# A change to a kernel

A Trainium2 kernel in Tile for eight cores. Each change is traced through the code before it is run; then its result is given, and at the end why.

## The inputs

From the reference program:

~~~python
D_MODEL = 1024
BATCH = 1
SEQ = 1024
DEPTH = 2
CHUNK = 64
N_MIXERS = 2
N_SB_LAYERS = (DEPTH + 1) // 2
N_CV_LAYERS = DEPTH // 2
SB_HEADS = 16
SB_HEAD_DIM = D_MODEL // SB_HEADS
Q_BLOCK = 128
CONV_WIDTH = 31
N_EXPERTS = 16
N_GROUPS = 4
EXPERTS_PER_GROUP = N_EXPERTS // N_GROUPS
TOP_K = 2
D_EXPERT = 512
EXPERT_BLOCK = 256
NORM_EPS = 1e-6
kernel_name = "hybrid_stickbreak_conformer_groupmoe"
_drawn_inputs = setup_float32
def setup_float32(seed: int = 0) -> dict:
    key = jax.random.key(0)
    ks = jax.random.split(key, 24)
    D, F, E = D_MODEL, D_EXPERT, N_EXPERTS
    nrm = lambda k, shape, s: jax.random.normal(k, shape, jnp.float32) * s
    return {
        "x": nrm(ks[0], (BATCH, SEQ, D), 1.0),
        "c": nrm(ks[1], (BATCH, D), 1.0),
        "norm1_g": 1.0 + nrm(ks[2], (DEPTH, D), 0.02),
        "norm2_g": 1.0 + nrm(ks[3], (DEPTH, D), 0.02),
        "w_ada": nrm(ks[4], (DEPTH, D, 6 * D), 0.5 * D ** -0.5),
        "b_ada": nrm(ks[5], (DEPTH, 6 * D), 0.02),
        "sb_w_qkv": nrm(ks[6], (N_SB_LAYERS, D, 3 * D), D ** -0.5),
        "sb_w_o": nrm(ks[7], (N_SB_LAYERS, D, D), D ** -0.5),
        "cv_w_in": nrm(ks[8], (N_CV_LAYERS, D, 2 * D), D ** -0.5),
        "cv_b_in": nrm(ks[9], (N_CV_LAYERS, 2 * D), 0.02),
        "cv_w_dw": nrm(ks[10], (N_CV_LAYERS, CONV_WIDTH, D), CONV_WIDTH ** -0.5),
        "cv_b_dw": nrm(ks[11], (N_CV_LAYERS, D), 0.02),
        "cv_ln_g": 1.0 + nrm(ks[12], (N_CV_LAYERS, D), 0.02),
        "cv_ln_b": nrm(ks[13], (N_CV_LAYERS, D), 0.02),
        "cv_w_out": nrm(ks[14], (N_CV_LAYERS, D, D), D ** -0.5),
        "cv_b_out": nrm(ks[15], (N_CV_LAYERS, D), 0.02),
        "w_router": nrm(ks[16], (D, E), D ** -0.5),
        "b_router": nrm(ks[17], (E,), 0.01),
        "moe_w_gate": nrm(ks[18], (DEPTH, E, D, F), D ** -0.5),
        "moe_w_up": nrm(ks[19], (DEPTH, E, D, F), D ** -0.5),
        "moe_w_down": nrm(ks[20], (DEPTH, E, F, D), F ** -0.5),
        "final_g": 1.0 + nrm(ks[21], (D,), 0.02),
    }
def setup_float32(seed=0):
    import zlib
    import numpy as np
    out = dict(_drawn_inputs(seed))
    spreads = {}
    factors = {'cv_b_in': 4.233,
     'cv_b_dw': 3.283,
     'cv_ln_g': 3.633,
     'cv_ln_b': 4.353,
     'cv_b_out': 3.555,
     'final_g': 2.75}
    for name, (base, spread) in spreads.items():
        noise = np.random.default_rng([zlib.crc32(name.encode()), seed]).standard_normal(out[name].shape)
        drawn = base * np.exp(spread * noise) if base else spread * noise
        out[name] = __import__('jax').numpy.asarray(drawn.astype(out[name].dtype))
    for name, factor in factors.items():
        out[name] = (out[name] * factor).astype(out[name].dtype)
    return out
def setup_inputs():
    return {k: jnp.asarray(v).astype(jnp.bfloat16) for k, v in setup_float32(0).items()}
~~~

## The kernel

This version passes the check below.

~~~python
from concourse import mybir, masks
import concourse.bass as bass
from concourse.kernels.custom_comms import mesh
BF = mybir.dt.bfloat16
F32 = mybir.dt.float32
A = mybir.ActivationFunctionType
OP = mybir.AluOpType
AX = mybir.AxisListType
G = [list(range(8))]
EPS = 1e-6
NEG = -1e30
def input_shard_spec():
    ax = ("core_a", "core_b", "hbm")
    return {
        "cv_w_dw": (None, None, ax),
        "cv_b_dw": (None, ax),
    }
def kernel(tc, ins, outs):
    nc = tc.nc
    pid = nc.partition_id()
    out = outs[0]
    V, S, GP, PE = nc.vector, nc.scalar, nc.gpsimd, nc.tensor
    def bc(ap, n):
        return ap.unsqueeze(len(ap.shape)).broadcast_to(list(ap.shape) + [n])
    def bck(ap, k):
        sh = list(ap.shape)
        return ap.unsqueeze(1).broadcast_to([sh[0], k] + sh[1:])
    with tc.sbuf_pool(name="cst", bufs=1) as cst, tc.psum_pool(name="ps", bufs=1) as pp:
        def big(name, shape=(128, 1024), dt=F32):
            return pp.tile(list(shape), dt, name=name, tag="big", bufs=3)
        def sm(name, shape=(128, 512), dt=F32):
            return pp.tile(list(shape), dt, name=name, tag="sm", bufs=2)
        ident = cst.tile([128, 128], BF, name="ident")
        masks.make_identity(nc, ident[:])
        identf = cst.tile([128, 128], F32, name="identf")
        V.tensor_copy(identf[:], ident[:])
        mhalf = cst.tile([128, 1], F32, name="mhalf")
        V.memset(mhalf[:], -0.5)
        ones = cst.tile([128, 128], BF, name="ones")
        V.memset(ones[:], 1.0)
        tri8 = cst.tile([128, 128], BF, name="tri8")
        V.memset(tri8[:], -8.0)
        GP.affine_select(out=tri8[:], in_=tri8[:], pattern=[[-1, 128]], compare_op=OP.is_ge, fill=0.0, base=0, channel_multiplier=1)
        negm = cst.tile([128, 128], BF, name="negm")
        V.memset(negm[:], NEG)
        GP.affine_select(out=negm[:], in_=negm[:], pattern=[[-1, 128]], compare_op=OP.is_ge, fill=0.0, base=0, channel_multiplier=1)
        tris = cst.tile([128, 128], BF, name="tris")
        V.memset(tris[:], 1.0)
        GP.affine_select(out=tris[:], in_=tris[:], pattern=[[1, 128]], compare_op=OP.is_gt, fill=0.0, base=0, channel_multiplier=-1)
        iota = cst.tile([128, 64], F32, name="iota")
        GP.iota(iota[:], pattern=[[1, 64]], base=0, channel_multiplier=0, allow_small_or_imprecise_dtypes=True)
        wz = cst.tile([128, 512], BF, name="wz")
        V.memset(wz[:], 0.0)
        def warm(n, dep=None, t=None):
            if t is None:
                t = big("warm", (128, 512))
            for i in range(n):
                m = PE.matmul(t[:], ident[:], wz[:], start=True, stop=True)
                if i == 0:
                    after(m, dep)
        cT = cst.tile([128, 8], BF, name="cT")
        nc.scalar.dma_start(out=cT[:], in_=ins["c"].rearrange("a (p k) -> p (a k)", k=8))
        pa_cm = tc.sbuf_pool(name="pa", bufs=1)
        pa = pa_cm.__enter__()
        xo = pa.tile([128, 1024], BF, name="xo")
        nc.sync.dma_start(out=xo[:], in_=ins["x"][0][bass.ds(pid * 128, 128), :])
        wav = ins["w_ada"].rearrange("l (p k) n -> l p k n", k=8)
        wa0 = pa.tile([128, 8, 256], BF, name="wa0")
        nc.sync.dma_start(out=wa0[:], in_=wav[0][:, :, bass.ds(pid * 256, 256)])
        rows1 = cst.tile([128, 128], BF, name="rows1")
        rows2 = cst.tile([128, 128], BF, name="rows2")
        V.memset(rows2[:], 0.0)
        nc.sync.dma_start(out=rows1[0:96, :], in_=ins["b_ada"].rearrange("l (b p) -> (l b) p", p=128))
        nc.sync.dma_start(out=rows1[96:112, :], in_=ins["norm1_g"].rearrange("l (b p) -> (l b) p", p=128))
        nc.sync.dma_start(out=rows1[112:128, :], in_=ins["norm2_g"].rearrange("l (b p) -> (l b) p", p=128))
        wq = pa.tile([128, 8, 3, 128], BF, name="wq")
        wqv = ins["sb_w_qkv"][0].rearrange("(k p) n -> p k n", p=128)
        for i in range(2):
            nc.sync.dma_start(out=wq[:, :, i, :], in_=wqv[:, :, bass.ds(pid * 128 + 1024 * i, 128)])
        wr = cst.tile([128, 8, 16], BF, name="wr")
        brb = cst.tile([128, 16], BF, name="brb")
        nc.sync.dma_start(out=rows2[0:8, :], in_=ins["cv_ln_g"].rearrange("l (b p) -> (l b) p", p=128))
        nc.sync.dma_start(out=rows2[8:16, :], in_=ins["cv_ln_b"].rearrange("l (b p) -> (l b) p", p=128))
        nc.sync.dma_start(out=rows2[16:24, :], in_=ins["cv_b_out"].rearrange("l (b p) -> (l b) p", p=128))
        nc.sync.dma_start(out=rows2[24:32, :], in_=ins["final_g"].rearrange("(b p) -> b p", p=128))
        nc.sync.dma_start(out=rows2[32:63, :], in_=ins["cv_w_dw"][0])
        nc.sync.dma_start(out=rows2[63:64, :], in_=ins["cv_b_dw"][:, :])
        nc.sync.dma_start(out=rows2[64:65, :], in_=ins["cv_b_in"][:, bass.ds(pid * 128, 128)])
        nc.sync.dma_start(out=rows2[65:66, :], in_=ins["cv_b_in"][:, bass.ds(pid * 128 + 1024, 128)])
        nc.sync.dma_start(out=wr[:], in_=ins["w_router"].rearrange("(k p) e -> p k e", p=128))
        nc.sync.dma_start(out=brb[:], in_=ins["b_router"][:].partition_broadcast(128))
        cf = cst.tile([128, 8], F32, name="cf")
        S.activation(cf[:], cT[:], A.Tanh, scale=0.5)
        V.tensor_scalar(cf[:], cf[:], 0.5, 0.5, OP.mult, OP.add)
        V.tensor_tensor(cf[:], cf[:], cT[:], OP.mult)
        ch = cst.tile([128, 8, 2], BF, name="ch")
        V.tensor_copy(ch[:, :, 0], cf[:])
        V.tensor_tensor(ch[:, :, 1], cf[:], ch[:, :, 0], OP.subtract)
        qA = [pa.tile([128, 1024], BF, name=f"qA{h}") for h in range(2)]
        kA = [pa.tile([128, 8, 128], BF, name=f"kA{h}") for h in range(2)]
        sel = pa.tile([128, 8, 8], BF, name="sel")
        V.memset(sel[:], 1.0)
        GP.affine_select(out=sel[:], in_=sel[:], pattern=[[1, 8], [-1, 8]], compare_op=OP.is_gt, fill=0.0, base=0, channel_multiplier=0)
        cH = [pa.tile([128, 8, 128], BF, name=f"cH{h}") for h in range(2)]
        for h in range(2):
            c0 = 64 - 64 * h
            V.memset(cH[h][:], 0.0)
            V.memset(qA[h][c0:c0 + 64], 0.0)
            for o in (c0, c0 + 32):
                V.tensor_scalar(kA[h][o:o + 32], ident[o:o + 32, o:o + 8].unsqueeze(2).broadcast_to([32, 8, 128]), -8.0, None, OP.mult)
        jk = pa.tile([128, 1024], BF, name="jk")
        ss = pa.tile([128, 1], F32, name="ss")
        S.activation(jk[:], xo[:], A.Square, scale=1.0 / 32, accum_out=ss[:])
        GP.tensor_scalar(ss[:], ss[:], EPS, None, OP.add)
        GP.tensor_tensor(ss[:], ss[:], mhalf[:], OP.pow)
        xn = pa.tile([128, 1024], BF, name="xn")
        V.tensor_scalar(xn[:], xo[:], ss[:], None, OP.mult)
        par1 = cst.tile([128, 128], F32, name="par1")
        par2 = cst.tile([128, 128], F32, name="par2")
        t = sm("prT", (128, 128), BF)
        PE.transpose(t[:], rows1[:], ident[:])
        V.tensor_copy(par1[:], t[:])
        b_ada = par1[:, 0:96].rearrange("p (l b) -> p l b", l=2)
        n1g = par1[:, 96:112].rearrange("p (l k) -> p l k", l=2)
        n2g = par1[:, 112:128].rearrange("p (l k) -> p l k", l=2)
        lng, lnb, bout, fing = par2[:, 0:8], par2[:, 8:16], par2[:, 16:24], par2[:, 24:32]
        wdw, bdw, bina, bing = par2[:, 32:63], par2[:, 63:64], par2[:, 64:65], par2[:, 65:66]
        wo = cst.tile([128, 8, 1024], BF, name="wo", tag="wo")
        wcin = cst.tile([128, 8, 2, 128], BF, name="wcin")
        wg = cst.tile([128, 2, 8, 512], BF, name="wg")
        wu = cst.tile([128, 2, 8, 512], BF, name="wu")
        wd = cst.tile([128, 2, 4, 1024], BF, name="wd")
        diag = cst.tile([128, 25, 128], BF, name="diag")
        def after(dma, ins_):
            if ins_ is None:
                return
            tc.add_manual_dep(dma.ins, ins_.ins.name, mybir.DependencyInfo(mybir.DependencyClass.Sync, mybir.DependencyReason.DATA), reason="load order")
        def load_moe(l, dep=None, es=(0, 1)):
            for e in es:
                after(nc.sync.dma_start(out=wg[:, e], in_=ins["moe_w_gate"][l][bass.ds(pid + 8 * e, 1)].rearrange("a (k p) f -> p (a k) f", p=128)), dep)
                after(nc.sync.dma_start(out=wu[:, e], in_=ins["moe_w_up"][l][bass.ds(pid + 8 * e, 1)].rearrange("a (k p) f -> p (a k) f", p=128)), dep)
                after(nc.sync.dma_start(out=wd[:, e], in_=ins["moe_w_down"][l][bass.ds(pid + 8 * e, 1)].rearrange("a (k p) f -> p (a k) f", p=128)), dep)
        mod = cst.tile([128, 2, 48], F32, name="mod")
        am = cst.tile([128, 2, 2, 8], F32, name="am")
        wrp = cst.tile([128, 2, 8, 16], F32, name="wrp")
        lbias = cst.tile([128, 2, 16], F32, name="lbias")
        xT = cst.tile([128, 8, 128], F32, name="xT")
        def ada(pm, mo, o, wa, n):
            for j in range(n):
                for k in range(8):
                    PE.matmul(pm[:, o + j, :], wa[:, k, j * 128:(j + 1) * 128], ch[:, k, :], start=(k == 0), stop=(k == 7))
            pms = pa.tile([128, n, 2], F32, name=f"pms{n}")
            V.tensor_copy(pms[:], pm[:, o:o + n])
            V.tensor_tensor(mo[:, o:o + n], pms[:, :, 0], pms[:, :, 1], OP.add)
        pm = sm("ada0", (128, 2, 2))
        mo0 = pa.tile([128, 2], F32, name="mo0")
        ada(pm, mo0, 0, wa0, 2)
        mg0 = pa.tile([128, 8, 2], F32, name="mg0")
        mesh.tile_mesh_allgather_device(tc, mg0[:], mo0[:], "R p f -> S p R f", replica_groups=G)
        xnp = [big(f"xnp{i}", (128, 4, 128), BF) for i in range(2)]
        for k in range(8):
            PE.transpose(xnp[k % 2][:, k // 2], xn[:, k * 128:(k + 1) * 128], ident[:])
        V.tensor_tensor(mod[:, 0, 0:16], mg0[:].rearrange("p r f -> p (r f)"), b_ada[:, 0, 0:16], OP.add)
        amop = V.scalar_tensor_tensor(am[:, 0, 0], mod[:, 0, 8:16], 1.0, n1g[:, 0], OP.add, OP.mult)
        howns = [pa.tile([128, 4, 128], BF, name=f"hown{i}") for i in range(2)]
        hT = [pa.tile([128, 8, 4, 128], BF, name=f"hT{i}") for i in range(2)]
        for hf in range(2):
            for k in range(4 * hf, 4 * hf + 4):
                if k % 2 == 0:
                    hlast = V.tensor_scalar(howns[0][:, k // 2], xnp[k % 2][:, k // 2], am[:, 0, 0, k:k + 1], mod[:, 0, k:k + 1], OP.mult, OP.add)
                else:
                    S.activation(howns[1][:, k // 2], xnp[k % 2][:, k // 2], A.Identity, scale=am[:, 0, 0, k:k + 1], bias=mod[:, 0, k:k + 1])
        for hf in range(2):
            mesh.tile_mesh_allgather_device(tc, hT[hf][:].rearrange("p r k t -> p r (k t)"), howns[hf][:].rearrange("p k t -> p (k t)"), "R p f -> S p R f", replica_groups=G, stream=f"h{hf}")
        t = big("xot", (128, 1024), BF)
        for k in range(8):
            PE.transpose(t[:, k * 128:(k + 1) * 128], xo[:, k * 128:(k + 1) * 128], ident[:])
        after(V.tensor_copy(xT[:], t[:].rearrange("p (k t) -> p k t", k=8)), hlast)
        t = sm("prT", (128, 128), BF)
        PE.transpose(t[:], rows2[:], ident[:])
        after(V.tensor_copy(par2[:], t[:]), hlast)
        wrf = cst.tile([128, 8, 16], F32, name="wrf")
        after(V.tensor_copy(wrf[:], wr[:]), hlast)
        br2 = cst.tile([128, 16], F32, name="br2")
        after(V.tensor_scalar(br2[:], brb[:], 2.0, None, OP.mult), hlast)
        iotab = cst.tile([128, 64], BF, name="iotab")
        V.tensor_copy(iotab[:], iota[:])
        onesf = cst.tile([1, 128], F32, name="onesf")
        V.memset(onesf[:], 1.0)
        for j in range(6, 31):
            after(V.tensor_scalar(diag[:, j - 6], ident[:], wdw[:, j:j + 1], 0.5, OP.mult, OP.mult), hlast)
        warm(12, amop)
        pqk = [big("pqk") for _ in range(2)]
        gate = None
        for hf in range(2):
            for i in range(2):
                for c in range(2):
                    for k in range(4):
                        mm = PE.matmul(pqk[i][:, c * 512:(c + 1) * 512], wq[:, 2 * k + hf, i, :], hT[hf][:, 4 * c:4 * c + 4, k], start=(hf == 0 and k == 0), stop=(hf == 1 and k == 3))
                        if gate is None:
                            gate = mm
        wa0b = pa.tile([128, 8, 512], BF, name="wa0b")
        wa1 = pa.tile([128, 8, 768], BF, name="wa1")
        after(nc.sync.dma_start(out=wq[:, :, 2, :], in_=wqv[:, :, bass.ds(pid * 128 + 2048, 128)]), gate)
        d = nc.sync.dma_start(out=wa0b[:], in_=wav[0][:, :, bass.ds(pid * 512 + 2048, 512)])
        after(d, gate)
        after(nc.sync.dma_start(out=wa1[:], in_=wav[1][:, :, bass.ds(pid * 768, 768)]), gate)
        d = nc.sync.dma_start(out=wo[:], in_=ins["sb_w_o"][0].rearrange("(k p) n -> p k n", p=128))
        after(d, gate)
        load_moe(0, gate)
        wiv = ins["cv_w_in"][0].rearrange("(k p) n -> p k n", p=128)
        for h in range(2):
            hp = slice(64 * h, 64 * h + 64)
            kv = kA[h][hp].rearrange("p j s -> p (j s)")
            for c in range(2):
                cs = slice(512 * c, 512 * c + 512)
                V.tensor_copy(kv[:, cs], pqk[1][hp, cs])
                S.copy(qA[h][hp, cs], pqk[0][hp, cs])
        def scores(p, h, j, hh, rows, stop):
            for lo, hi in spans(j):
                o = lo - base(j)
                dg = lo == 128 * j
                PE.matmul(p[:, o:o + hi - lo], kA[h][rows, j], qA[h][rows, lo:hi], start=True, stop=stop and not dg)
                if dg:
                    PE.matmul(p[:, o:o + 128], ident[:], negm[:], start=False, stop=stop)
        def base(j):
            return 0 if j < 4 else 512
        def spans(j):
            return [(128 * j, 512), (512, 1024)] if j < 4 else [(128 * j, 1024)]
        units1 = [(0, j) for j in range(4)] + [(2, j) for j in range(4, 8)] + [(1, j) for j in range(4)]
        units2 = [(0, j) for j in range(4)] + [(1, j) for j in range(4)] + [(2, j) for j in range(4, 8)]
        sp = {}
        full = slice(0, 128)
        def emit_z(u, rows_of, stop):
            h, j = u
            p = big("pz")
            if h < 2:
                scores(p[:], h, j, 0, rows_of(h), stop)
                return p, [(h, p[:])]
            vs = []
            for hh in range(2):
                vw = p[:, 512 * hh:512 * hh + 512]
                scores(vw, hh, j, hh, rows_of(hh), stop)
                vs.append((hh, vw))
            return p, vs
        def act_views(u, p):
            h, j = u
            if h < 2:
                return p[:, 128 * j:1024]
            return p[:].rearrange("p (h c) -> p h c", h=2)[:, :, 128 * j - 512:512]
        v = pa.tile([128, 8, 128], BF, name="v")
        pv = None
        pc = {}
        def softplus(u, p):
            h, j = u
            w = 1024 - 128 * j
            if h < 2:
                t = pa.tile([128, w], BF, name=f"sp{h}{j}")
                S.activation(t[:], act_views(u, p), A.Softplus, scale=0.125)
                sp[h, j] = t[:]
            else:
                t = pa.tile([128, 2, w], BF, name=f"sp2{j}")
                S.activation(t[:], act_views(u, p), A.Softplus, scale=0.125)
                sp[0, j], sp[1, j] = t[:, 0], t[:, 1]
        def carries(u):
            h, j = u
            for hh in ((h,) if h < 2 else (0, 1)):
                first = hh not in pc
                if first:
                    pc[hh] = sm(f"pc{hh}", (128, 8, 8))
                for tb in range(j, 8):
                    if j == 0 and tb > 0:
                        continue
                    PE.matmul(pc[hh][:, tb], sp[hh, j][:, (tb - j) * 128:(tb - j) * 128 + 128], sel[:, j], start=first, stop=(tb == 7 and j == (7 if hh == 0 else 3)))
                    first = False
        def finish_carry(h):
            c0 = 64 - 64 * h
            V.tensor_copy(cH[h][:, :, c0:c0 + 8], pc[h][:])
            V.tensor_tensor(cH[h][:, :, c0 + 32:c0 + 40], pc[h][:], cH[h][:, :, c0:c0 + 8], OP.subtract)
            pt = sm(f"pct{h}", (128, 8, 128), BF)
            for tb in range(8):
                PE.transpose(pt[:, tb], cH[h][:, tb], ident[:])
            return V.tensor_copy(qA[h][c0:c0 + 64, :], pt[c0:c0 + 64].rearrange("p b t -> p (b t)"))
        zs = {}
        hrows = lambda h: full
        zs[0] = emit_z(units1[0], hrows, True)
        pv = big("pv", (128, 8, 128))
        zs[1] = emit_z(units1[1], hrows, True)
        for i, u in enumerate(units1):
            softplus(u, zs.pop(i)[0])
            if i < 8:
                for k in range(8):
                    PE.matmul(pv[:, i], hT[k % 2][:, i, k // 2], wq[:, k, 2, :], start=(k == 0), stop=(k == 7))
                if i == 3 or i == 7:
                    V.tensor_copy(v[:, i - 3:i + 1], pv[:, i - 3:i + 1])
            if i + 2 < len(units1):
                zs[i + 2] = emit_z(units1[i + 2], hrows, True)
            carries(u)
            if i == 8:
                finish_carry(0)
            if i == 9:
                pm = big("ada1", (128, 10, 2))
                mo1 = pa.tile([128, 10], F32, name="mo1")
                ada(pm, mo1, 0, wa0b, 4)
                ada(pm, mo1, 4, wa1, 6)
                mg1 = pa.tile([128, 8, 10], F32, name="mg1")
                mesh.tile_mesh_allgather_device(tc, mg1[:], mo1[:], "R p f -> S p R f", replica_groups=G)
        qa1 = finish_carry(1)
        po = [None, None]
        oT = pa.tile([128, 8, 128], BF, name="oT")
        def second(u):
            h, j = u
            p, vs = emit_z(u, lambda hh: full, False)
            for hh, vw in vs:
                for lo, hi in spans(j):
                    o = lo - base(j)
                    PE.matmul(vw[:, o:o + hi - lo], tri8[:], sp[hh, j][:, lo - 128 * j:hi - 128 * j], start=False, stop=True)
            return p, vs
        zs = {0: second(units2[0]), 1: second(units2[1])}
        for i, u in enumerate(units2):
            h, j = u
            p, _ = zs.pop(i)
            if h < 2:
                at = pa.tile([128, 1024], BF, name="at", bufs=3)
                S.activation(at[:, 128 * j:], act_views(u, p), A.Exp, scale=0.125)
                ats = [(h, at[:], 0)]
            else:
                at = pa.tile([128, 2, 512], BF, name="at2", bufs=2)
                S.activation(at[:, :, 128 * j - 512:], act_views(u, p), A.Exp, scale=0.125)
                ats = [(0, at[:, 0], 512), (1, at[:, 1], 512)]
            if i + 2 < len(units2):
                zs[i + 2] = second(units2[i + 2])
            for hh, a_, o in ats:
                first = po[hh] is None
                if first:
                    po[hh] = sm(f"po{hh}", (128, 8, 64))
                for tb in range(j, 8):
                    avlast = PE.matmul(po[hh][:, tb], a_[:, tb * 128 - o:tb * 128 - o + 128], v[:, j, 64 * hh:64 * hh + 64], start=first, stop=(j == 7))
                    first = False
        otop = V.tensor_copy(oT[:, :, 0:64], po[0][:])
        S.copy(oT[:, :, 64:128], po[1][:])
        ogt = pa.tile([128, 8, 128], BF, name="ogt")
        mesh.tile_mesh_alltoall_device(tc, ogt[:], oT[:], replica_groups=G)
        wiv = ins["cv_w_in"][0].rearrange("(k p) n -> p k n", p=128)
        m0 = V.tensor_tensor(mod[:, 0, 16:48].rearrange("p (r f) -> p r f", r=8), mg1[:, :, 0:4], b_ada[:, 0, 16:48].rearrange("p (r f) -> p r f", r=8), OP.add)
        after(m0, qa1)
        V.tensor_tensor(mod[:, 1].rearrange("p (r f) -> p r f", r=8), mg1[:, :, 4:10], b_ada[:, 1].rearrange("p (r f) -> p r f", r=8), OP.add)
        V.scalar_tensor_tensor(am[:, 0, 1], mod[:, 0, 32:40], 1.0, n2g[:, 0], OP.add, OP.mult)
        V.scalar_tensor_tensor(am[:, 1, 0], mod[:, 1, 8:16], 1.0, n1g[:, 1], OP.add, OP.mult)
        V.scalar_tensor_tensor(am[:, 1, 1], mod[:, 1, 32:40], 1.0, n2g[:, 1], OP.add, OP.mult)
        sh2b = cst.tile([128, 2, 8], BF, name="sh2b")
        V.tensor_copy(sh2b[:], mod[:, :, 24:32])
        for l in range(2):
            V.tensor_tensor(wrp[:, l], wrf[:], bc(am[:, l, 1], 16), OP.mult)
        bgu = cst.tile([128, 2, 2, 2, 4], F32, name="bgu")
        def shift_logits(l, dep):
            pb = sm("pb", (128, 16))
            for k in range(8):
                mm = PE.matmul(pb[:], mod[:, l, 24 + k:25 + k].broadcast_to([128, 128]), wrf[:, k], start=(k == 0), stop=(k == 7))
                if k == 0:
                    after(mm, dep)
            V.tensor_copy(lbias[:, l], pb[:])
        def shift_expert(l, es, dep):
            pbb = sm("pbb", (128, 16))
            for e in es:
                for gi, w in ((0, wg), (1, wu)):
                    for f in range(4):
                        c = 8 * e + 4 * gi + f
                        for k in range(8):
                            mm = PE.matmul(pbb[:, c:c + 1], w[:, e, k, f * 128:(f + 1) * 128], sh2b[:, l, k:k + 1], start=(k == 0), stop=(k == 7))
                            if c % 8 == 0 and k == 0:
                                after(mm, dep)
            c0, c1 = 8 * es[0], 8 * es[-1] + 8
            V.tensor_copy(bgu[:, l].rearrange("p e g f -> p (e g f)")[:, c0:c1], pbb[:, c0:c1])
        shift_logits(0, avlast)
        shift_expert(0, (0,), avlast)
        warm(12, avlast)
        og = cst.tile([128, 8, 128], BF, name="og")
        for i in range(2):
            pt = sm("pog", (128, 4, 128), BF)
            for r in range(4):
                ogate = PE.transpose(pt[:, r], ogt[:, 4 * i + r], ident[:])
            if i == 0:
                V.tensor_copy(og[:, 0:4], pt[:])
            else:
                S.copy(og[:, 4:8], pt[:])
        for i in range(2):
            after(nc.sync.dma_start(out=wcin[:, :, i, :], in_=wiv[:, :, bass.ds(pid * 128 + 1024 * i, 128)]), ogate)
        pa_cm.__exit__(None, None, None)
        with tc.sbuf_pool(name="pb", bufs=1) as pb_:
            t16 = lambda n, sh=(128, 16), dt=F32: pb_.tile(list(sh), dt, name=n)
            ys = pb_.tile([128, 2, 4, 1024], BF, name="ys")
            GP.memset(ys[:, :, 2:4], 0.0)
            lastop = [None]
            def rstd(src):
                r = pb_.tile([128, 1], F32, name="rstd", bufs=2)
                lastop[0] = V.tensor_scalar(r[:], src, EPS, None, OP.add)
                GP.tensor_tensor(r[:], r[:], mhalf[:], OP.pow)
                return r
            def scaled(o, i, col, n):
                if n % 2:
                    return V.tensor_scalar(o, i, col, None, OP.mult)
                return S.activation(o, i, A.Identity, scale=col)
            def proj_router(l, src, w, scale):
                rt = big("rt", (128, 2, 512))
                pt = big("pt", (128, 1024), BF)
                xb = pb_.tile([128, 8, 128], BF, name="xb")
                sq = pb_.tile([128, 8, 128], BF, name="sq", tag="sq")
                def tail(n):
                    PE.matmul(rt[:, 0, 0:16], xT[:, n], wrp[:, l, n], start=(n == 0), stop=(n == 7))
                    PE.matmul(rt[:, 1, 0:1], sq[:, n], ones[:, 0:1], start=(n == 0), stop=(n == 7))
                    PE.transpose(pt[:, n * 128:(n + 1) * 128], xb[:, n], ident[:])
                wt = big("warm", (128, 512))
                for n in range(8):
                    p = sm("pj", (128, 128))
                    for k in range(8):
                        PE.matmul(p[:], w[:, k, n * 128:(n + 1) * 128], src[:, k], start=(k == 0), stop=(k == 7))
                        if l == 1 and n == 0 and k < 7:
                            warm(2, None, wt)
                    V.scalar_tensor_tensor(xT[:, n], p[:], scale[:, n:n + 1], xT[:, n], OP.mult, OP.add)
                    S.activation(sq[:, n], xT[:, n], A.Square, scale=1.0 / 32)
                    scaled(xb[:, n], xT[:, n], am[:, l, 1, n:n + 1], n)
                    if n > 0:
                        tail(n - 1)
                tail(7)
                return rt, pt
            def moe(l, rt, pt, after_n):
                r = rstd(rt[:, 1, 0:1])
                warm(4, lastop[0])
                shift_expert(l, (1,), lastop[0])
                warm(6, lastop[0])
                lg = t16("lg")
                V.scalar_tensor_tensor(lg[:], rt[:, 0, 0:16], r[:], lbias[:, l], OP.mult, OP.add)
                th = t16("th")
                S.activation(th[:], lg[:], A.Tanh, scale=0.5)
                ht = pb_.tile([128, 1024], BF, name="ht")
                for i in range(2):
                    S.activation(ht[:, 512 * i:512 * i + 512], pt[:, 512 * i:512 * i + 512], A.Identity, scale=r[:])
                sel = t16("sel", (128, 4, 2, 2))
                V.tensor_tensor(sel[:].rearrange("p a b c -> p (a b c)"), th[:], br2[:], OP.add)
                mx, mn = t16("mx", (128, 4, 2)), t16("mn", (128, 4, 2))
                V.tensor_tensor(mx[:], sel[:, :, :, 0], sel[:, :, :, 1], OP.max)
                V.tensor_tensor(mn[:], sel[:, :, :, 0], sel[:, :, :, 1], OP.min)
                m1, m2, u = t16("m1", (128, 4)), t16("m2", (128, 4)), t16("u", (128, 4))
                V.tensor_tensor(m2[:], mx[:, :, 0], mx[:, :, 1], OP.min)
                V.tensor_tensor(u[:], mn[:, :, 0], mn[:, :, 1], OP.max)
                V.tensor_tensor(m1[:], mx[:, :, 0], mx[:, :, 1], OP.max)
                V.tensor_tensor(m2[:], m2[:], u[:], OP.max)
                gs = t16("gs", (128, 4))
                V.tensor_tensor(gs[:], m1[:], m2[:], OP.add)
                mk0 = t16("mk0", dt=BF)
                mk = t16("mk", dt=BF)
                v3 = lambda t: t[:].rearrange("p (g e) -> p g e", g=4)
                V.tensor_tensor(v3(mk0), sel[:].rearrange("p a b c -> p a (b c)"), bc(m2[:], 4), OP.is_ge)
                gmx = t16("gmx", (128, 1))
                V.reduce_max(gmx[:], gs[:], axis=AX.X)
                ge = t16("ge", (128, 4), BF)
                V.tensor_scalar(ge[:], gs[:], gmx[:], None, OP.is_ge)
                V.tensor_tensor(v3(mk), v3(mk0), bc(ge[:], 4), OP.mult)
                ppc = sm("ppos", (128, 2, 16))
                PE.matmul(ppc[:, 0], tris[:], mk[:], start=True, stop=True)
                PE.matmul(ppc[:, 1], ones[:], mk[:], start=True, stop=True)
                pen = t16("pen")
                V.tensor_scalar(pen[:], mk[:], -1000.0, 1000.0, OP.mult, OP.add)
                pos = t16("pos", dt=BF)
                V.tensor_tensor(pos[:], pen[:], ppc[:, 0], OP.add)
                P = [pb_.tile([128, 2, 8, 32], BF, name=f"P{i}") for i in range(2)]
                for hf in range(2):
                    V.tensor_tensor(P[hf][:], bc(pos[:].rearrange("p (e s) -> p e s", e=2), 32),
                                    iotab[:, hf * 32:hf * 32 + 32].unsqueeze(1).unsqueeze(1).broadcast_to([128, 2, 8, 32]), OP.is_equal)
                xs = [pb_.tile([128, 2, 8, 8, 32], BF, name=f"xs{i}", tag=f"xs{i}") for i in range(2)]
                xr = [pb_.tile([128, 2, 8, 8, 32], BF, name=f"xr{i}", tag=f"xr{i}") for i in range(2)]
                def dispatch(e, hf):
                    for sh in range(2):
                        p = big("pg", (128, 8, 128))
                        for k in range(8):
                            PE.matmul(p[:, k], ht[:, k * 128:(k + 1) * 128], P[hf][:, e, 4 * sh:4 * sh + 4].rearrange("p s c -> p (s c)"), start=True, stop=True)
                        dst = xs[hf][:, e, 4 * sh:4 * sh + 4].rearrange("p s k c -> p k s c")
                        srcv = p[:].rearrange("p k (s c) -> p k s c", s=4)
                        if sh == 0:
                            V.tensor_copy(dst, srcv)
                        else:
                            S.copy(dst, srcv)
                    mesh.tile_mesh_alltoall_device(tc, xr[hf][:, e].rearrange("p r k c -> p r (k c)"), xs[hf][:, e].rearrange("p s k c -> p s (k c)"), replica_groups=G, stream=f"d{e}{hf}")
                dispatch(0, 0)
                cs = t16("cs", (128, 8, 2))
                V.tensor_copy(cs[:], ppc[:, 1].rearrange("p (e s) -> p s e", e=2))
                cr = t16("cr", (128, 8, 2))
                mesh.tile_mesh_alltoall_device(tc, cr[:], cs[:], replica_groups=G, stream="cnt")
                dispatch(1, 0)
                cm = t16("cm", (128, 5))
                V.reduce_max(cm[:, 2:3], ppc[:, 1], axis=AX.X)
                V.reduce_max(cm[:, 0:2], cr[:].rearrange("p r e -> p e r"), axis=AX.X)
                mc = t16("mc", (128, 1))
                V.tensor_tensor(mc[:], cm[:, 0:1], cm[:, 1:2], OP.max)
                for i, o in ((3, -32.0), (4, -16.0)):
                    V.scalar_tensor_tensor(cm[:, i:i + 1], cm[:, 2:3], o, mc[:], OP.add, OP.max)
                ci = t16("ci", (128, 5), mybir.dt.int32)
                V.tensor_copy(ci[:], cm[:])
                dispatch(0, 1)
                dispatch(1, 1)
                cnt = [nc.values_load(ci[0:1, e:e + 1], min_val=0, max_val=128) for e in range(5)]
                yr = pb_.tile([128, 2, 4, 1024], BF, name="yr")
                def ffn(e, hf, ts):
                    n = 128 * len(ts)
                    hid = pb_.tile([128, 4, n], BF, name="hid", bufs=2)
                    for f2 in range(2):
                        pgu = big("pgu", (128, 2, 2, 256))
                        for gi, w in ((0, wg), (1, wu)):
                            for fi in range(2):
                                f = 2 * f2 + fi
                                for k in range(8):
                                    rhs = xr[hf][:, e, :, k].rearrange("p r (t c) -> p t r c", t=2)[:, ts[0]:ts[-1] + 1]
                                    PE.matmul(pgu[:, gi, fi, 0:n], w[:, e, k, f * 128:(f + 1) * 128], rhs, start=(k == 0), stop=(k == 7))
                        for fi in range(2):
                            f = 2 * f2 + fi
                            sg = pb_.tile([128, n], BF, name="sg", bufs=3)
                            S.activation(sg[:], pgu[:, 0, fi, 0:n], A.Silu, bias=bgu[:, l, e, 0, f:f + 1])
                            V.scalar_tensor_tensor(hid[:, f], pgu[:, 1, fi, 0:n], bgu[:, l, e, 1, f:f + 1], sg[:], OP.add, OP.mult)
                    for i, t in enumerate(ts):
                        for c in range(2):
                            py = sm("py")
                            for f in range(4):
                                mm = PE.matmul(py[:], hid[:, f, i * 128:(i + 1) * 128], wd[:, e, f, c * 512:(c + 1) * 512], start=(f == 0), stop=(f == 3))
                            if c == 0:
                                V.tensor_copy(ys[:, e, 2 * hf + t, 0:512], py[:])
                            else:
                                S.copy(ys[:, e, 2 * hf + t, 512:1024], py[:])
                    return mm
                def send(e, hf):
                    mesh.tile_mesh_alltoall_device(tc, yr[:, e, 2 * hf:2 * hf + 2], ys[:, e, 2 * hf:2 * hf + 2], "R (S s) t d -> S (R s) t d", replica_groups=G, stream=f"y{e}{hf}")
                fl = ffn(0, 0, [0, 1])
                send(0, 0)
                s0 = t16("s0")
                V.tensor_scalar(s0[:], th[:], 0.5, 0.5, OP.mult, OP.add)
                ws, wsum = t16("ws"), t16("wsum", (128, 1))
                V.tensor_tensor(ws[:], mk[:], s0[:], OP.mult)
                V.reduce_sum(wsum[:], ws[:], axis=AX.X)
                V.reciprocal(wsum[:], wsum[:])
                V.tensor_scalar(ws[:], ws[:], wsum[:], None, OP.mult)
                PW = pb_.tile([128, 2, 4, 8, 16], BF, name="PW")
                wsv = ws[:].rearrange("p (e s) -> p e s", e=2)
                for t in range(4):
                    V.tensor_tensor(PW[:, :, t], P[t // 2][:, :, :, 16 * (t % 2):16 * (t % 2) + 16], bc(wsv, 16), OP.mult)
                pt2 = sm("pt2", (128, 8, 128), BF)
                for i in range(8):
                    mm = PE.transpose(pt2[:, i], PW[:, i // 4, i % 4].rearrange("p s c -> p (s c)"), ident[:])
                    if i == 0:
                        after(mm, fl)
                pwt = pb_.tile([128, 8, 128], BF, name="pwt")
                S.copy(pwt[:], pt2[:])
                ffn(1, 0, [0, 1])
                send(1, 0)
                def combine():
                    for n in range(8):
                        p = sm("pc", (128, 128))
                        for i, (t, e) in enumerate((t, e) for t in range(4) for e in range(2)):
                            PE.matmul(p[:], yr[:, e, t, n * 128:(n + 1) * 128], pwt[:, 4 * e + t], start=(i == 0), stop=(i == 7))
                        V.scalar_tensor_tensor(xT[:, n], p[:], mod[:, l, 40 + n:41 + n], xT[:, n], OP.mult, OP.add)
                        after_n(n)
                with tc.If(cnt[3] > 32):
                    for e in range(2):
                        with tc.If(cnt[e] > 32):
                            ffn(e, 1, [0])
                    with tc.If(cnt[4] > 48):
                        for e in range(2):
                            with tc.If(cnt[e] > 48):
                                ffn(e, 1, [1])
                        with tc.If(cnt[2] > 64):
                            wov = t16("wov")
                            V.scalar_tensor_tensor(wov[:], pos[:], 64.0, ws[:], OP.is_ge, OP.mult)
                            hfm = pb_.tile([128, 8, 128], BF, name="hfm", tag="xa")
                            pth = sm("pth", (128, 8, 128), BF)
                            for k in range(8):
                                PE.transpose(pth[:, k], ht[:, k * 128:(k + 1) * 128], ident[:])
                            for k in range(8):
                                S.activation(hfm[:, k], pth[:, k], A.Identity, bias=mod[:, l, 24 + k:25 + k])
                            ow = [pb_.tile([128, 8, 512], BF, name=f"ow{i}", tag=t) for i, t in ((0, "xs0"), (1, "ow1"))]
                            owd = pb_.tile([128, 4, 1024], BF, name="owd", tag="xs1")
                            oh = pb_.tile([128, 4, 128], BF, name="oh")
                            og_ = pb_.tile([128, 128], BF, name="og_")
                            wcol = t16("wcol", (128, 1))
                            wb = t16("wb", (128, 128))
                            yw = t16("yw", (128, 128))
                            with tc.For_i(0, 16) as e:
                                for t, w in zip(ow, ("moe_w_gate", "moe_w_up")):
                                    nc.sync.dma_start(out=t[:], in_=ins[w][l][bass.ds(e, 1)].rearrange("a (k p) f -> p (a k) f", p=128))
                                nc.sync.dma_start(out=owd[:], in_=ins["moe_w_down"][l][bass.ds(e, 1)].rearrange("a (k p) f -> p (a k) f", p=128))
                                V.tensor_copy(wcol[:], wov[:, bass.ds(e, 1)])
                                pw_ = sm("pw_", (128, 128))
                                PE.matmul(pw_[:], wcol[:].broadcast_to([128, 128]), identf[:], start=True, stop=True)
                                V.tensor_copy(wb[:], pw_[:])
                                for f in range(4):
                                    pf = sm("pf", (128, 2, 128))
                                    for gi in range(2):
                                        for k in range(8):
                                            PE.matmul(pf[:, gi], ow[gi][:, k, f * 128:(f + 1) * 128], hfm[:, k], start=(k == 0), stop=(k == 7))
                                    S.activation(og_[:], pf[:, 0], A.Silu)
                                    V.tensor_tensor(oh[:, f], og_[:], pf[:, 1], OP.mult)
                                for n in range(8):
                                    py_ = sm("py_", (128, 128))
                                    for f in range(4):
                                        PE.matmul(py_[:], owd[:, f, n * 128:(n + 1) * 128], oh[:, f], start=(f == 0), stop=(f == 3))
                                    V.tensor_tensor(yw[:], py_[:], wb[:], OP.mult)
                                    V.scalar_tensor_tensor(xT[:, n], yw[:], mod[:, l, 40 + n:41 + n], xT[:, n], OP.mult, OP.add)
                send(0, 1)
                send(1, 1)
                combine()
            rt, pt = proj_router(0, og, wo, mod[:, 0, 16:24])
            xa = pb_.tile([128, 8, 128], BF, name="xa", tag="xa")
            ha = [pb_.tile([128, 8, 4, 128], BF, name=f"ha{i}", tag=f"xs{i}") for i in range(2)]
            sqc = pb_.tile([128, 8, 128], BF, name="sqc", tag="sq")
            rowp = []
            def conv_input(n):
                scaled(xa[:, n], xT[:, n], am[:, 1, 0, n:n + 1], n)
                S.activation(sqc[:, n], xT[:, n], A.Square, scale=1.0 / 32)
                if n == 0:
                    rowp.append(big("prow", (128, 1)))
                PE.matmul(rowp[0][:], sqc[:, n], ones[:, 0:1], start=(n == 0), stop=(n == 7))
                if n % 4 == 3:
                    i = n // 4
                    mesh.tile_mesh_allgather_device(tc, ha[i][:].rearrange("p r k t -> p r (k t)"), xa[:, 4 * i:4 * i + 4].rearrange("p k t -> p (k t)"), "R p f -> S p R f", replica_groups=G, stream=f"c{i}")
            moe(0, rt, pt, conv_input)
            rrow = rstd(rowp[0][:])
            rall = pb_.tile([128, 8, 1], F32, name="rall")
            mesh.tile_mesh_allgather_device(tc, rall[:], rrow[:], "R p f -> S p R f", replica_groups=G, stream="row")
            gb = pb_.tile([128, 8], F32, name="gb")
            V.tensor_tensor(gb[:], mod[:, 1, 16:24], bout, OP.mult)
            V.tensor_tensor(xT[:], xT[:], bc(gb[:], 128), OP.add)
            sh1 = pb_.tile([128, 8], BF, name="sh1")
            V.tensor_copy(sh1[:], mod[:, 1, 0:8])
            pbi = sm("pbi", (128, 2))
            for i in range(2):
                for k in range(8):
                    pbiop = PE.matmul(pbi[:, i:i + 1], wcin[:, k, i, :], sh1[:, k:k + 1], start=(k == 0), stop=(k == 7))
            ba = pb_.tile([128, 1], F32, name="ba")
            V.tensor_tensor(ba[:], pbi[:, 0:1], bina, OP.add)
            bg = pb_.tile([128, 1], F32, name="bg")
            V.tensor_tensor(bg[:], pbi[:, 1:2], bing, OP.add)
            V.tensor_scalar(bg[:], bg[:], 0.5, None, OP.mult)
            up = pb_.tile([128, 30 + 1024], BF, name="up")
            V.memset(up[:, 0:30], 0.0)
            pu = [big(f"pu{i}", (128, 2, 512)) for i in range(2)]
            gate3 = []
            def u_mm(i, c):
                for gi in (1, 0):
                    for k in range(4):
                        mm = PE.matmul(pu[gi][:, c], wcin[:, 4 * i + k, gi, :], ha[i][:, 4 * c:4 * c + 4, k], start=(i == 0 and k == 0), stop=(i == 1 and k == 3))
                        if i == 1 and c == 0 and k == 0 and gi == 1:
                            gate3.append(mm)
            warm(8, pbiop)
            u_mm(0, 0)
            u_mm(0, 1)
            u_mm(1, 0)
            prb = big("prb", (128, 2, 512))
            rbc = pb_.tile([128, 4, 512], F32, name="rbc", tag="xr0")
            gl = pb_.tile([128, 4, 512], F32, name="gl", tag="xr1")
            for c in range(2):
                for q in range(4):
                    PE.matmul(prb[:, c, q * 128:(q + 1) * 128], rall[:, 4 * c + q].broadcast_to([128, 128]), identf[:], start=True, stop=True)
                S.copy(rbc[:, c], prb[:, c])
            u_mm(1, 1)
            gate3 = gate3[0]
            wout = cst.tile([128, 8, 1024], BF, name="wout", tag="wo")
            after(nc.sync.dma_start(out=wout[:], in_=ins["cv_w_out"][0].rearrange("(k p) n -> p k n", p=128)), gate3)
            load_moe(1, gate3, (0,))
            for c in range(2):
                t1, t2 = gl[:, c], gl[:, 2 + c]
                V.tensor_tensor(t1, pu[1][:, c], rbc[:, c], OP.mult)
                S.activation(t1, t1, A.Tanh, scale=0.5, bias=bg[:])
                V.tensor_tensor(t2, pu[0][:, c], rbc[:, c], OP.mult)
                S.activation(t2, t2, A.Identity, bias=ba[:])
                V.scalar_tensor_tensor(up[:, 30 + c * 512:30 + (c + 1) * 512], t1, 1.0, t2, OP.add, OP.mult)
            NV = 6
            cv = pb_.tile([128, 8, 128], BF, name="cv", tag="cv")
            wdh = pb_.tile([128, 31], F32, name="wdh")
            V.tensor_scalar(wdh[:], wdw, 0.5, None, OP.mult)
            for c in range(2):
                p = sm("pcv")
                acc = pb_.tile([128, 512], F32, name="acc", bufs=2)
                V.tensor_scalar(acc[:], up[:, c * 512:c * 512 + 512], wdh[:, 0:1], bdw, OP.mult, OP.add)
                for j in range(1, NV):
                    V.scalar_tensor_tensor(acc[:], up[:, j + c * 512:j + c * 512 + 512], wdh[:, j:j + 1], acc[:], OP.mult, OP.add)
                for j in range(NV, 31):
                    mm = PE.matmul(p[:], diag[:, j - NV], up[:, j + c * 512:j + c * 512 + 512], start=(j == NV), stop=(j == 30))
                cvop = V.tensor_tensor(cv[:, 4 * c:4 * c + 4].rearrange("p s t -> p (s t)"), p[:], acc[:], OP.add)
            shift_logits(1, mm)
            shift_expert(1, (0,), mm)
            warm(6, cvop)
            cg = pb_.tile([128, 8, 128], BF, name="cg")
            mesh.tile_mesh_alltoall_device(tc, cg[:], cv[:], replica_groups=G, stream="row")
            pmu = sm("pmu", (128, 128))
            for k in range(8):
                mm = PE.matmul(pmu[:], ones[:], cg[:, k], start=(k == 0), stop=(k == 7))
            load_moe(1, mm, (1,))
            mu = pb_.tile([128, 128], F32, name="mu")
            muop = V.tensor_scalar(mu[:], pmu[:], 1.0 / 1024, None, OP.mult)
            warm(4, muop)
            pvar = sm("pvar", (128, 1))
            ucs = []
            for i in range(2):
                uc = pb_.tile([128, 4, 128], F32, name=f"uc{i}")
                V.tensor_tensor(uc[:], cg[:, 4 * i:4 * i + 4], bck(mu[:], 4), OP.subtract)
                sqv = pb_.tile([128, 4, 128], BF, name=f"sqv{i}")
                S.activation(sqv[:], uc[:], A.Square, scale=1.0 / 32)
                for k in range(4):
                    PE.matmul(pvar[:], sqv[:, k], ones[:, 0:1], start=(i == 0 and k == 0), stop=(i == 1 and k == 3))
                ucs.append(uc)
            rv1 = rstd(pvar[:])
            warm(12, lastop[0])
            rv = sm("prv", (128, 128))
            PE.matmul(rv[:], rv1[:].broadcast_to([128, 128]), identf[:], start=True, stop=True)
            ac = pb_.tile([128, 8, 128], BF, name="ac", tag="cv")
            for i in range(2):
                V.tensor_tensor(ucs[i][:], ucs[i][:], bck(rv[:], 4), OP.mult)
                for k in range(4):
                    S.activation(ac[:, 4 * i + k], ucs[i][:, k], A.Silu, scale=lng[:, 4 * i + k:4 * i + k + 1], bias=lnb[:, 4 * i + k:4 * i + k + 1])
            rt, pt = proj_router(1, ac, wout, mod[:, 1, 16:24])
            sqf = pb_.tile([128, 8, 128], BF, name="sqf", tag="sq")
            fo = pb_.tile([128, 8, 128], F32, name="fo")
            fs = pb_.tile([128, 2, 512], BF, name="fs", tag="cv")
            fa = [pb_.tile([128, 8, 512], BF, name=f"fa{i}", tag=f"xs{i}") for i in range(2)]
            fps = []
            def final_stats(n):
                scaled(fo[:, n], xT[:, n], fing[:, n:n + 1], n)
                if n == 0:
                    fps.append(big("pfs", (128, 1)))
                if n % 4 == 0:
                    fps.append(big("ptf", (128, 512)))
                i = n // 4
                PE.transpose(fps[1 + i][:, (n % 4) * 128:(n % 4) * 128 + 128], fo[:, n], identf[:])
                S.activation(sqf[:, n], xT[:, n], A.Square, scale=1.0 / 32)
                PE.matmul(fps[0][:], sqf[:, n], ones[:, 0:1], start=(n == 0), stop=(n == 7))
                if n % 4 == 3:
                    V.tensor_copy(fs[:, i], fps[1 + i][:])
                    mesh.tile_mesh_allgather_device(tc, fa[i][:], fs[:, i], "R p f -> S p R f", replica_groups=G, stream=f"f{i}")
            moe(1, rt, pt, final_stats)
            rf = rstd(fps[0][:])
            rfa = pb_.tile([128, 8, 1], F32, name="rfa")
            mesh.tile_mesh_allgather_device(tc, rfa[:], rf[:], "R p f -> S p R f", replica_groups=G, stream="frow")
            fz = [pb_.tile([128, 2, 4, 512], BF, name=f"fz{i}", tag=f"xr{i}") for i in range(2)]
            ov = out[0].rearrange("(h r p) (i d) -> i h p r d", p=128, h=2, i=2)
            for i in range(2):
                for h in range(2):
                    z = fz[h][:, i]
                    for r in range(4):
                        if h == 0:
                            V.tensor_scalar(z[:, r], fa[i][:, 4 * h + r], rfa[:, 4 * h + r], None, OP.mult)
                        else:
                            S.activation(z[:, r], fa[i][:, 4 * h + r], A.Identity, scale=rfa[:, 4 * h + r])
                    nc.sync.dma_start(out=ov[i, h], in_=z)
~~~

## The check

Each version is built for the chip and then run in the instruction-level simulator with its race detector on. The run must end, and the outputs must be finite and agree with the reference within bounds. A version can fail by a data race, a semaphore race, a deadlock, NaN or inf, wrong values, a read of memory that it has not written, or a refusal by the build. The simulator fills memory that was never written with NaN and refuses most reads of bytes that still belong to an earlier tile. Tile gives a tile its slot at its first write; tiles of one tag take their slots in the order in which the code first writes them, while other ready work may be reordered; a deadlock over slots is found when the kernel is built. The race detector takes semaphore waits and drains, with what follows from them, as order. Queue order serves between TensorE's matmuls and transposes, except in the row-tile case below; on another engine it does not order a compute instruction's write after an earlier compute instruction's read, whatever the distance. It also counts as data races, when nothing orders them, two engines on one PSUM bank and 32-partition quadrant, reads included; two matmuls from different row tiles of one tiling mode into one bank and quadrant; and two Pool instructions in which different Q7 cores both read or both write the same 16 partitions, the cores being counted from each operand's start partition. A wait on an engine's compute instruction covers its earlier compute instructions. Most reads of SBUF or PSUM bytes last written under another tensor's name are refused, padding included.

## Change 1, to the kernel above

~~~diff
--- before.py
+++ after.py
@@ -501,11 +501,11 @@
                 dispatch(1, 1)
                 cnt = [nc.values_load(ci[0:1, e:e + 1], min_val=0, max_val=128) for e in range(5)]
                 yr = pb_.tile([128, 2, 4, 1024], BF, name="yr")
-                def ffn(e, hf, ts):
+                def ffn(e, hf, ts, cond=False):
                     n = 128 * len(ts)
                     hid = pb_.tile([128, 4, n], BF, name="hid", bufs=2)
                     for f2 in range(2):
-                        pgu = big("pgu", (128, 2, 2, 256))
+                        pgu = big("pgu", (128, 2, 2, 256)) if not cond else big("pgu", (128, 2, 2, 128))
                         for gi, w in ((0, wg), (1, wu)):
                             for fi in range(2):
                                 f = 2 * f2 + fi
@@ -558,10 +558,12 @@
                             PE.matmul(p[:], yr[:, e, t, n * 128:(n + 1) * 128], pwt[:, 4 * e + t], start=(i == 0), stop=(i == 7))
                         V.scalar_tensor_tensor(xT[:, n], p[:], mod[:, l, 40 + n:41 + n], xT[:, n], OP.mult, OP.add)
                         after_n(n)
-                with tc.If(cnt[3] > 32):
+                pg0 = big('pg0', (128, 512))
+                with tc.If(cnt[3] > 32) as more:
                     for e in range(2):
                         with tc.If(cnt[e] > 32):
                             ffn(e, 1, [0])
+                    warm(10, None, pg0)
                     with tc.If(cnt[4] > 48):
                         for e in range(2):
                             with tc.If(cnt[e] > 48):
@@ -603,6 +605,8 @@
                                         PE.matmul(py_[:], owd[:, f, n * 128:(n + 1) * 128], oh[:, f], start=(f == 0), stop=(f == 3))
                                     V.tensor_tensor(yw[:], py_[:], wb[:], OP.mult)
                                     V.scalar_tensor_tensor(xT[:, n], yw[:], mod[:, l, 40 + n:41 + n], xT[:, n], OP.mult, OP.add)
+                with more.Else():
+                    warm(20, None, pg0)
                 send(0, 1)
                 send(1, 1)
                 combine()
~~~

### Trace

1. The hunks in order.
 - `ffn` gains `cond=False`; with `cond` true, `pgu` would be (128, 2, 2, 128) in tag "big".
 - Before the outer If, `pg0 = big('pg0', (128, 512))` names a new tile of tag "big" (bufs=3), and the If is bound as `more`.
 - Inside the If, after the two `ffn(e, 1, [0])` blocks, `warm(10, None, pg0)` adds ten matmuls into `pg0`.
 - After the If body, `with more.Else(): warm(20, None, pg0)` adds twenty matmuls into `pg0`.

2. Is the `cond` branch ever taken? The calls are `ffn(0, 0, [0, 1])`, `ffn(1, 0, [0, 1])`, `ffn(e, 1, [0])` and `ffn(e, 1, [1])`. None passes `cond`, so every `pgu` keeps its (128, 2, 2, 256) shape: 1024 fp32, 4096 bytes, two banks. The first hunk is inert.

3. Is `Else` placed legally? It must directly follow its If. `with more.Else():` stands at the If's indentation right after the body closes, with `send(0, 1)` after it. Nested Ifs are closed before that. The placement fits.

4. Are the operands legal? `warm` with `t` given runs `PE.matmul(t[:], ident[:], wz[:], start=True, stop=True)`. Output is 512 fp32 = 2048 bytes, one bank; `ident` is [128,128] and `wz` [128,512], both BF, written at the start. `after(m, None)` returns at once. The slot for "big" is 4096 bytes, so `pg0` fits. PSUM total: 3 × 2 banks + 2 × 1 bank = 8, unchanged.

5. Where does `pg0` get its slot? At its first write, which is inside the If, after the `pgu` tiles of `ffn(0,1,[0])` and `ffn(1,1,[0])` in code order. The `tile()` call before the If does not take one. The second arm writes the same tile.

6. Can slots of "big" run out? The tiles live around the If must be listed. `rt` and `pt` are taken in `proj_router`; `rt` is last read at `V.scalar_tensor_tensor(lg[:], rt[:, 0, 0:16], ...)` and `pt` at the `ht` activations, both before dispatch. `wt` has only matmul accesses. The four dispatches use `pg` tiles, eight in all, each read by one copy. The unconditional `ffn` calls use four `pgu`, each released after its Silu and hid operations. All those readers precede the If.

7. What of tiles taken after it? `combine` calls `conv_input`, whose `rowp` is `big("prow")`, first written after the If/Else. In layer 1, `pfs` and two `ptf` take three slots. `pg0` is last accessed in the Else arm, so its release comes after the Else and before those. At most two `pgu` of the nested `ffn(e, 1, [1])` and `pg0` coexist: three slots, with `pgu` released after each use. One `ffn` alone needs one slot at a time to progress. No cycle follows.

8. Does a tile spanning an If and its Else break tracking? A tile first written in a conditional and still live afterwards is the unusual point. In the If arm `pg0` stays allocated across the nested Ifs because the Else touches it later. Other tiles already cross Ifs: `ys` is written inside and read by `send(0, 1)`, and `xT` is updated in the `For_i`. Those were first written outside, however. For `pg0`, the slot is a fixed address settled at scheduling, and the scheduler walks both arms. At run time, whichever arm runs, the write goes to that address.

9. Are waits across the arms consistent? Taking the Else skips the earlier arm's matmuls. The Else matmuls need no order after those, since one run takes only one arm. The WAR on the slot's earlier tenant must be covered in both arms. If that tenant is an `ffn(e,1,·)` `pgu` inside the If, its readers V and S do not run in the Else case; if it is an unconditional `pgu`, its readers' waits are needed on either path. A wait emitted only inside the If could leave the Else without it. Conditional blocks are discrete scheduling units, and the existing nested Ifs already skip `pgu` tiles and then take `prow` from the same tag. That path relies on the same joining of clocks. Moreover `pt2` and `py` of the unconditional part precede.

10. Is `pg0` ever read? No line reads it. All matmuls have `start=True, stop=True` over finite zeros, so no NaN and no accumulation survives. Later tenants of the slot begin with `start=True` matmuls or transposes, which clear the bits. An unread tile already exists: `wt` and every default `warm`.

11. Could Else warming collide on banks? `pg0` owns its bank while live; `py` copies read tag "sm" banks. No two engines share it.

12. Values are untouched: the reference path is unchanged, and branch conditions are the same on entry. The riskiest access is the first `pg0` write in the Else; it is closed as far as the lines show by `with more.Else():` directly after the If, one tile at a fixed slot and TensorE-only accesses. The Trainium skill does not say how the clocks join between arms, so some doubt stays. The forecast is a pass.

Verdict before the run: it passes the check (chance of passing: 69 in 100).

### Result

The version deadlocked.

~~~text
concourse.bass_interp.DeadlockException: Deadlock detected!
Tile pgu_1911 (needed by I-1908, BassTileConditionalBlock from kernel.py::567) is waiting for a slot of tag 'big' of pool 'ps' (bufs=3); only 1 of that tag's slots is held (by pg0_1712), but this control-flow block can't start until as many are free as its body uses.
If the tiles on a line above must be live at the same time, raise bufs= for their tag or give some of them another tag.
Core 0 deadlocked waiting for tile slot pgu_1911 (space=PSUM, bytes=524288, tag=Some("big_ps_105")) in instruction I-1908
~~~

## Trying a fix

The message says that block `kernel.py::567`, the nested `with tc.If(cnt[4] > 48)`, cannot start: `pg0_1712` holds one of the 3 "big" slots, and the block waits for as many free slots as its body uses. The two `ffn(e, 1, [1])` calls make four `pgu` tiles, so the body likely uses all three. `warm(10, None, pg0)` first writes `pg0` just before this block, and `warm(20, None, pg0)` in the Else writes it last. Its release therefore comes after the block that waits for it. The shared `pg0 = big('pg0', (128, 512))` set this off. A repair must end the first warm tile's life before line 567. PSUM's 8 banks are taken, so `bufs` cannot grow; a separate tile per arm keeps both warm-ups.

~~~diff
--- before.py
+++ after.py
@@ -559,10 +559,9 @@
                         V.scalar_tensor_tensor(xT[:, n], p[:], mod[:, l, 40 + n:41 + n], xT[:, n], OP.mult, OP.add)
                         after_n(n)
-                pg0 = big('pg0', (128, 512))
                 with tc.If(cnt[3] > 32) as more:
                     for e in range(2):
                         with tc.If(cnt[e] > 32):
                             ffn(e, 1, [0])
-                    warm(10, None, pg0)
+                    warm(10)
                     with tc.If(cnt[4] > 48):
                         for e in range(2):
@@ -607,5 +606,5 @@
                                     V.scalar_tensor_tensor(xT[:, n], yw[:], mod[:, l, 40 + n:41 + n], xT[:, n], OP.mult, OP.add)
                 with more.Else():
-                    warm(20, None, pg0)
+                    warm(20)
                 send(0, 1)
                 send(1, 1)
~~~

Each `warm` call now makes its own "big" tile, whose last access is its last matmul. The first tile can be released before the `cnt[4]` block, leaving three slots free, and the Else needs only one. PSUM stays at 8 banks. The new risk is a fault the deadlock hid, such as a missing wait at the If/Else join for a slot used in only one arm; the existing conditional `pgu` tiles already need such a join, so a pass is likely. Chance of passing: 88 in 100.

The patched version passed the check.

The run confirms that giving each arm its own warm tile clears the slot wait, and that the check finds no race or wrong value in the version with separate tiles. It does not show how a tile shared by both arms would fare at the join, since no version that builds has one. The patched version was not run on a chip. Ending the first warm tile's life before line 567 was not the only possible repair: writing `pg0` for the first time after that block would also leave its slot free there, though that was not run. The patch cures the fault for the check and keeps both warm-ups, giving up only the shared `pg0`. It does not test `cond=True`, which no call passes.

## Why change 1 failed

The deciding rule comes from the message: a block "can't start until as many are free as its body uses". With one slot held, two are free, so the demand must exceed two. The tag has three slots and the patched block could start, so the demand is three: the four `pgu` of the body, capped by `bufs=3`. Before the change, no "big" tile lived across the nested block.

On a chip. The build stops while the instructions are being ordered, so no program exists and nothing reaches a chip.

The trace in hindsight. Step 7 went wrong: "At most two `pgu` of the nested `ffn(e, 1, [1])` and `pg0` coexist: three slots, with `pgu` released after each use." It assumed that a conditional body takes its slots one tile at a time, as straight code does. Step 9 did say that blocks are discrete scheduling units but used that only for waits, not for slots.

Step 7 itself placed the release of `pg0` after the Else; setting that beside the nested block, whose body names four `pgu`, closes the cycle.

Step 12 therefore looked at the wrong place, the join of clocks between arms and the first write in the Else. The build stopped before that question could matter, and the patched version, with no shared tile, does not answer it. The sizes in steps 2 and 4 recount correctly.

To carry over. When a change keeps a tile live across a Tile If block that does not use it, find its last accessor, subtract its slot and any other slot so held across the block from the tag's `bufs`, and compare the rest with what the block's whole body needs before it can start. A tile shared by an If arm and its Else stays held across every block nested in the If arm after its first write.
